# A change to a kernel

A Trainium2 kernel in raw Bass. Each change is traced through the code before it is run; then its result is given, and at the end why.

## The inputs

From the reference program:

~~~python
D_MODEL = 1024
BATCH = 1
SEQ = 512
DEPTH = 2
N_MIXERS = 2
EPS = 1e-6
POOL_WINDOWS = (2, 4, 8, 16)
N_POOL_GROUPS = len(POOL_WINDOWS)
POOL_GROUP_DIM = D_MODEL // N_POOL_GROUPS
HEAD_DIM = 64
N_HEADS = D_MODEL // HEAD_DIM
D_ATTN = N_HEADS * HEAD_DIM
ATTN_PATTERNS = ((128, 1), (512, 4), (2048, 16))
N_ATTN_GROUPS = len(ATTN_PATTERNS)
HEAD_GROUPS = tuple(N_HEADS // N_ATTN_GROUPS + (1 if g < N_HEADS % N_ATTN_GROUPS else 0) for g in range(N_ATTN_GROUPS))
ROPE_THETA = 10000.0
D_FF = -(-8 * D_MODEL // (3 * 256)) * 256
N_POOL_LAYERS = (DEPTH + 1) // 2
N_ATTN_LAYERS = DEPTH // 2
NEG_INF = -1e30
MIX_WIDTH = D_MODEL
SGU_CHUNK = 128
SGU_WIDTH = MIX_WIDTH // 2
SGU_GROUPS = 4
SGU_GROUP_DIM = SGU_WIDTH // SGU_GROUPS
ATT_WIDTH = MIX_WIDTH - SGU_WIDTH
ATT_HEAD_DIM = 64
ATT_HEADS = ATT_WIDTH // ATT_HEAD_DIM
IDX_HEADS = 4
IDX_HEAD_DIM = 64
TOPK_MAX = 256
ROPE_THETA_2 = 500000.0
ROPE_FRACTION = 4
D_FF_2 = 2816
Q_BLOCK = 128
RMS_EPS = 1e-6
def setup_inputs(seed=0):
    out = dict(first_inputs(seed))
    for name, value in second_inputs(seed + 1).items():
        if name != "x":
            out[name + "_2"] = value
    return out
def setup_inputs(seed=0):
    import zlib
    import numpy as np
    out = dict(_drawn_inputs(seed))
    spreads = {}
    factors = {'ada_b_2': 3.999,
     'norm_ffn1_2': 8.0,
     'norm_mix_2': 6.584,
     'sgu_b_2': 8.0,
     'norm_ffn2_2': 8.0,
     'final_norm_2': 2.73}
    for name, (base, spread) in spreads.items():
        noise = np.random.default_rng([zlib.crc32(name.encode()), seed]).standard_normal(out[name].shape)
        drawn = base * np.exp(spread * noise) if base else spread * noise
        out[name] = __import__('jax').numpy.asarray(drawn.astype(out[name].dtype))
    for name, factor in factors.items():
        out[name] = (out[name] * factor).astype(out[name].dtype)
    return out
~~~

## The kernel

This version passes the check below. Parts that the changes do not touch are left out, as marked.

~~~python
from contextlib import ExitStack
import numpy as np
import concourse.bass as bass
from concourse import mybir
P = 128
S = 512
D = 1024
KC = D // P
NB = S // P
DFF = 2816
NF = DFF // P
HD = 64
# ... lines 13 to 20 left out
FR = mybir.dt.float32r
# ... lines 22 to 78 left out
def two_pi_parts():
    left, parts = 2.0 * np.pi, []
    for bits in (9, 9, 9):
        e = np.floor(np.log2(left))
        step = 2.0 ** (e - bits + 1)
        c = np.floor(left / step) * step
# ... lines 85 to 88 left out
def program(nc, x, norm_mix, norm_ffn, norm_final, pool_w_in, pool_w_group, pool_scale, pool_w_out,
# ... lines 90 to 92 left out
    with ExitStack() as ctx:
# ... lines 94 to 96 left out
        def place(name, shape, dt=F32, at=None):
            size = int(np.prod(shape[1:])) * 4
            if at is None:
                at = cursor[0]
                cursor[0] += (size + 31) // 32 * 32
                assert cursor[0] <= arena_at + 212480, (name, cursor[0] - arena_at)
            return nc.alloc_sbuf_tensor_at(name, shape, dt, offset=at)
        xT = place("xT", [P, KC, S])
        h_hi = place("h_hi", [P, KC, S], FR)
        h_lo = place("h_lo", [P, KC, S], FR)
        raw = place("raw", [P, RAW, SLAB])
        w_hi = place("w_hi", [P, SPL, SLAB], FR)
        w_lo = place("w_lo", [P, SPL, SLAB], FR)
# ... lines 110 to 115 left out
        diag_hi = place("diag_hi", [P, NB, P], FR, at=sq_at)
        diag_lo = place("diag_lo", [P, NB, P], FR, at=sq_at + S * 4)
        turn_hi = place("turn_hi", [P, 2, P], FR)
        ones_r = place("ones_r", [P, P], FR)
        sd4 = place("sd4", [P, 4, NB])
        work_at = cursor[0]
        work = place("work", [P, 4, S])
# ... lines 123 to 131 left out
        reg = cursor[0]
        REG_END = reg + 2 * NF * S * 4
        assert REG_END <= arena_at + 212480, REG_END - arena_at
        ident, upper = squares[:, 0, :], squares[:, 3, :]
        act_hi = place("act_hi", [P, NF, S], FR, at=reg)
        act_lo = place("act_lo", [P, NF, S], FR, at=reg + NF * S * 4)
        def layout(prefix, items):
            at, got = reg, {}
# ... lines 140 to 144 left out
        x_nat = place("x_nat", [P, NB, D], at=reg + 8 * S * 4)
        vrows = place("vrows", [P, P], at=reg + 16 * S * 4)
        brows = place("brows", [P, 2, P], at=reg + 16 * S * 4 + 512)
        uP = place("uP", [P, 8, S], at=ada_at)
        p_hi = place("p_hi", [P, 8, S], FR, at=reg + 8 * S * 4)
        p_lo = place("p_lo", [P, 8, S], FR, at=reg + 8 * S * 4 + NF * S * 4)
        winA = place("winA", [P, 2, S], at=reg + 17 * S * 4)
        pP = place("pP", [P, 2, S], at=reg + 19 * S * 4)
        BF = mybir.dt.bfloat16
        side = {"st_hi": place("st_hi", [P, 2, S], FR, at=ada_at), "st_lo": place("st_lo", [P, 2, S], FR, at=ada_at + 2 * S * 4),
# ... lines 155 to 158 left out
                "PTh": place("probsT_hi", [P, 2, PT_BLOCKS * P], FR, at=ada_at + 2 * S * 4),
                "PTl0": place("probsT_lo0", [P, PT_BLOCKS * P], FR, at=ada_at + 2 * S * 4 + 2 * PT_BLOCKS * P * 4)}
        assert 2 * S * 4 + 3 * PT_BLOCKS * P * 4 <= 12 * S * 4
        sel = place("sel", [P, 16, HD], FR, at=work_at + 2 * S * 4)
        def head_layout(prefix, n, more):
            got = layout(prefix, [("qTh", [P, n, S], FR), ("qTl", [P, n, S], FR), ("kTh", [P, n, S], FR),
                                  ("kTl", [P, n, S], FR)] + more)
            got["oT"] = place(prefix + "oT", [P, n, S], at=reg)
            got["fine"] = place(prefix + "fine", [P, 6, NB, 16], at=reg + 2 * n * S * 4)
            got["cTh"] = place(prefix + "cTh", [P, S], FR, at=reg + 3 * n * S * 4)
            got["cTl"] = place(prefix + "cTl", [P, S], FR, at=reg + (3 * n + 1) * S * 4)
            return got | side
        a1 = head_layout("a1_", 8, [("vN", [P, NB, 8 * P], F32), ("masks", [P, 3, TRI[NB]], BF), ("nmx", [P, 64], F32),
                                    ("den", [P, 64], F32)])
        a1["PTl1"] = place("a1_probsT_lo1", [P, PT_BLOCKS * P], FR, at=reg + 32 * S * 4)
        SCORE_AT = reg + (16 + 4 + 6 + 4 + 4) * S * 4
        a2 = head_layout("a2_", 4, [
            ("vNh", [P, NB, 4 * P], FR),
            ("iqTh", [P, 2, S], FR), ("iqTl", [P, 2, S], FR), ("ikTh", [P, 1, S], FR), ("ikTl", [P, 1, S], FR),
            ("uT", [P, 4, S], F32), ("vaN", [P, NB, 512], F32),
            ("score", [P, TRI[NB]], F32), ("causal", [P, TRI[NB]], BF), ("masks", [P, 1, TRI[NB]], BF),
            ("sguw", [P, 4, P], F32), ("wT", [P, 4, P], F32), ("bbc", [P, 4, P], F32),
            ("nmx", [P, 32], F32), ("den", [P, 32], F32), ("wi", [P, NB, 4], F32),
            ("m8", [P, 3, 8], F32)])
        a2["vNl"] = place("a2_vNl", [P, NB, 4 * P], FR, at=reg + 20 * S * 4)
        a2["PTl1"] = place("a2_probsT_lo1", [P, PT_BLOCKS * P], FR, at=SCORE_AT)
        assert PT_BLOCKS * P * 4 <= TRI[NB] * 6
        yT = place("yT", [P, KC, S], at=reg)
        y_nat = place("y_nat", [P, NB, D], at=reg + KC * S * 4)
        bank = [ctx.enter_context(nc.psum_tensor(f"bank{i}", [P, S], F32)) for i in range(8)]
        def sem(name):
            return ctx.enter_context(nc.semaphore(name))
        s_const = sem("consts_loaded")
        s_vecs = sem("vectors_loaded")
        s_xin = [sem(f"x_block{b}_loaded") for b in range(NB)]
        s_load = [sem(f"slab_loaded_slot{j}") for j in range(RAW)]
        s_ik2 = sem("index_weights_loaded")
        s_hi = sem("slab_hi_ready")
        s_lo = sem("slab_lo_ready")
        s_used = sem("slab_used_by_pe")
        s_x = sem("x_chunk_ready")
        s_sq = sem("square_ready")
# ... lines 201 to 206 left out
        s_hhi = sem("h_hi_ready")
        s_hlo = sem("h_lo_ready")
        s_actT = sem("tile_out_by_act")
# ... lines 210 to 239 left out
        s_wT = sem("sgu_w_ready")
# ... lines 241 to 245 left out
        s_sgu = sem("sgu_out_ready")
# ... lines 247 to 302 left out
        V0 = [0, 8, 12]
        ACT0 = {"pool": 0} | {f: 8 + NF * f for f in range(6)}
        ATT = [dict(nh=16, u0=0, h0=0, b=a1), dict(nh=8, u0=64, h0=16, b=a2), dict(nh=8, u0=96, h0=24, b=a2)]
        for t in ATT:
            t["nu"] = 4 * t["nh"]
        AT0, DT0, a, d = {}, {}, 0, 0
        for name in N0:
            AT0[name], DT0[name] = a, d
            if name == "pool_in":
                a += 8
            elif name.startswith("ffn"):
                a += NF
# ... lines 315 to 321 stand in the diff
        @block.sync
        def _(sp):
            def load(nb, src, i=0, shape=None):
                if nb >= RAW:
                    sp.wait_ge(s_lo, nb - RAW + 1 + 4 * i)
                dst = raw[:, nb % RAW, :].rearrange("p (k c) -> p k c", c=shape)
                return sp.dma_start(dst, src).then_inc(s_load[nb % RAW], 16)
            for b in range(NB):
                sp.dma_start(x_nat[:, b, :], x[0, b * P:(b + 1) * P, :]).then_inc(s_xin[b], 16)
            def load_list(name, srcs, c):
                for j, src in enumerate(srcs):
                    load(N0[name] + j, src, shape=c)
# ... lines 334 to 379 left out
        def _(pool):
# ... lines 381 to 410 left out
            def project_lo(m):
                nb = N0[f"proj{m}"]
                for n in range(nb + POOL_LO[0], nb + POOL_LO[1]):
# ... lines 414 to 416 left out
                    nc.gpsimd.tensor_tensor(w_lo[:, n % SPL, :], raw[:, n % RAW, :], w_hi[:, n % SPL, :].bitcast(F32),
                                            ALU.subtract).then_inc(s_lo, 1)
# ... lines 419 to 434 left out
        def _(act):
            steps = [0]
            def link(ins):
                steps[0] += 1
                ins.then_inc(s_act, 1)
                act.wait_ge(s_act, steps[0])
            def split_hi(nb, i=0):
                if nb >= n_slabs:
                    return
                act.wait_ge(s_load[nb % RAW], 16 * (nb // RAW + 1) + 16 * i)
                for m in (1, 2):
                    if nb == N0[f"proj{m}"] + 2:
                        act.wait_ge(s_ik2, 32 * m)
                if nb >= SPL:
                    act.wait_ge(s_used, nb - SPL + 1 + 4 * i)
                nc.scalar.activation(w_hi[:, nb % SPL, :], raw[:, nb % RAW, :], ACT.Copy).then_inc(s_hi, 1)
# ... lines 451 to 461 left out
            def norm_tail(q, hname, shift):
# ... lines 463 to 465 left out
                if q in LATE:
                    split_hi(N0[LATE[q]] + 1)
# ... lines 468 to 470 left out
                for k in range(KC):
                    act.wait_ge(s_htmp, HT0[hname] + k + 1)
                    if shift is None:
                        nc.scalar.activation(h_hi[:, k, :], work[:, k % 4, :], ACT.Copy).then_inc(s_hhi, 1)
                    else:
                        if k == 0:
                            act.wait_ge(s_mod, 18 if shift < 72 else 36)
                        nc.scalar.activation(h_hi[:, k, :], work[:, k % 4, :], ACT.Identity,
                                             bias=mod[:, shift + k:shift + k + 1]).then_inc(s_hhi, 1)
# ... lines 480 to 482 left out
            def ffn(f, q_next):
                nb, at, dt, aa = N0[f"ffn{f}"], AT0[f"ffn{f}"], DT0[f"ffn{f}"], ACT0[f]
                with act.Fori(0, NF // 2) as i:
                    split_hi(nb + 2, i)
                    split_hi(nb + 3, i)
                    for c in range(2):
                        act.wait_ge(s_used, nb + 2 + 4 * i)
                        nc.scalar.activation(work[:, c, :], bank[c][:], ACT.Silu).then_inc(s_actT, 1)
                    split_hi(nb + 4, i)
                    split_hi(nb + 5, i)
                    for c in range(2):
                        act.wait_ge(s_dveT, dt + c + 1 + 2 * i)
                        nc.scalar.activation(act_hi[:, bass.ds(i * 2 + c, 1), :], work[:, 2 + c:3 + c, :], ACT.Copy).then_inc(s_ahi, 1)
                for s in range(22):
                    if s < 21:
                        split_hi(nb + 44 + s + 2)
# ... lines 499 to 506 left out
            def out_phase(name, q_next):
                nb = N0[name]
                for j in range(4):
                    split_hi(nb + 2 * j + 2)
                    if j < 3:
                        split_hi(nb + 2 * j + 3)
                    residual_squares(q_next, (2 * j, 2 * j + 1))
            def out_rest(name, q_next):
                nb = N0[name]
                split_hi(nb + 5)
                for j in range(4):
                    if j < 3:
                        split_hi(nb + 6 + j)
                    residual_squares(q_next, (2 * j, 2 * j + 1))
            def project(m, groups, bufs):
                nb, at = N0[f"proj{m}"], AT0[f"proj{m}"]
                n, tile, staged = nb, 0, 0
                rotated = 0
                def relus(x0):
                    for x in (x0, x0 + 1):
# ... lines 527 to 530 left out
                        nc.scalar.activation(work[:, x % 2, 0:n], bank[6 + x % 2][:, 0:n], ACT.Relu).then_inc(s_relu, 1)
                turning = []
                for g, (slabs, tiles) in enumerate(groups + [(0, [])]):
                    if m and g == 3:
                        act.wait_ge(s_iw, m)
                        nc.scalar.activation(bufs["wi"][:].rearrange("p b h -> p (b h)"), bank[6][:, 0:16], ACT.Copy)\
                            .then_inc(s_wi, 1)
                    for j in range(slabs):
                        if m and 7 <= 2 * g + j <= 12:
                            relus(2 * (2 * g + j - 7))
                        split_hi(n + 2 + j)
                    n += slabs
                    for kind, idx in turning:
                        if kind == "v":
                            aux = bank[4 + (staged - len(turning) + turning.index((kind, idx))) % 2]
                            act.wait_ge(s_postmm, PO0[m] + staged - len(turning) + turning.index((kind, idx)) + 1)
                            nc.scalar.activation(bufs["vNh"][:, :, idx * P:(idx + 1) * P], aux[:].rearrange("p (b d) -> p b d", d=P),
                                                 ACT.Copy).then_inc(s_vh, 1)
                            continue
                        act.wait_ge(s_rot, RO0[m] + rotated + 1)
                        if kind == "ik":
                            nc.scalar.activation(bufs["ikTh"][HD:P, 0, :], bufs["rot"][0:HD, rotated % 2, :], ACT.Copy)
                            nc.scalar.activation(bufs["ikTh"][0:HD, 0, :], bufs["rot"][0:HD, rotated % 2, :], ACT.Copy)\
                                .then_inc(s_roth, 1)
                        else:
                            nc.scalar.activation(bufs[kind + "Th"][:, idx, :], bufs["rot"][:, rotated % 2, :], ACT.Copy)\
# ... lines 557 to 559 left out
                    for kind, idx in tiles:
                        act.wait_ge(s_used, n)
                        src = bank[2 * (g % 2) + idx % 2][:]
                        if kind == "u":
                            nc.scalar.activation(bufs["uT"][:, idx, :], src, ACT.Gelu).then_inc(s_actT, 1)
# ... lines 565 to 567 left out
                        if kind in ROTATED:
                            if kind == "ik":
                                rows = slice(HD, HD + IDX_HEADS)
                                nc.scalar.activation(bufs["score"][rows, 0:S], src[rows, :], ACT.Copy).then_inc(s_iwT, 1)
                            nc.scalar.activation(bufs["st_hi"][:, staged % 2, :], src, ACT.Copy).then_inc(s_actT, 1)
                        else:
                            nc.scalar.activation(bufs["st_v"][:, staged % 2, :], src,
                                                 ACT.Gelu if kind == "va" else ACT.Copy).then_inc(s_actT, 1)
                        staged += 1
            def mix(m):
# ... lines 578 to 581 left out
                def probs_hi(u):
# ... lines 583 to 587 left out
                    nc.scalar.activation(dst, bank[2 + u % 2][:, 0:(b + 1) * P].rearrange("p (n q) -> p n q", q=P), ACT.Copy)\
                        .then_inc(s_pth, 1)
                def o_out(h):
                    act.wait_ge(s_pv, h0 + h + 1)
                    rows = slice(HD * (h % 2), HD * (h % 2) + HD)
                    nc.scalar.activation(b_["oT"][rows, h // 2, :], bank[4][0:HD, :], ACT.Copy).then_inc(s_o, 1)
                for u in range(nu):
                    n = (u % 4 + 1) * P
                    act.wait_ge(s_masked, u0 + u + 1)
                    if u >= 2:
                        act.wait_ge(s_tr, u0 + u - 1)
                    nc.scalar.activation(b_["P"][:, u % 2, 0:n], bank[SCORE_BANKS[u % 3]][:, 0:n], ACT.Exp, scale=-1.0,
                                         bias=b_["nmx"][:, u:u + 1], accum_out=b_["den"][:, u:u + 1]).then_inc(s_exp, 1)
                    if u:
# ... lines 602 to 620 stand in the diff
                nc.scalar.activation(b_["cTh"][0:nh, :], bank[6][0:nh, :], ACT.Copy).then_inc(s_ch, 1)
                for n in range(nh // 2):
                    act.wait_ge(s_on, OT0[m] + n + 2)
                    nc.scalar.activation(h_hi[:, 4 + n, :], work[:, n % 2, :], ACT.Copy).then_inc(s_hhi, 1)
            def attention(m):
                t = ATT[m]
                u0, b_, nu, nh = t["u0"], t["b"], t["nu"], t["nh"]
                v_per_unit = nh // 8
                act.wait_ge(s_post, PO0[m] + (24 if m == 0 else 19))
                def probs_hi(u):
                    h, b = u // 4, u % 4
                    act.wait_ge(s_tr, u0 + u + 1)
# ... lines 633 to 635 left out
                    nc.scalar.activation(dst, bank[2 + u % 2][:, 0:(b + 1) * P].rearrange("p (n q) -> p n q", q=P), ACT.Copy)\
                        .then_inc(s_pth, 1)
                def o_out(h):
                    act.wait_ge(s_pv, t["h0"] + h + 1)
                    rows = slice(HD * (h % 2), HD * (h % 2) + HD)
                    nc.scalar.activation(b_["oT"][rows, h // 2, :], bank[4 + h % 2][0:HD, :], ACT.Copy).then_inc(s_o, 1)
                for u in range(nu):
                    b = u % 4
                    n = (b + 1) * P
                    if u < 4:
                        for c in range(v_per_unit * u, v_per_unit * (u + 1)):
                            nc.scalar.activation(h_hi[:, c + (4 if m else 0), :].rearrange("p (b d) -> p b d", d=P),
                                                 b_["vN"][:, :, c * P:(c + 1) * P], ACT.Copy).then_inc(s_vh, 1)
# ... lines 649 to 662 left out
                nc.scalar.activation(b_["cTh"][0:nh, :], bank[6][0:nh, :], ACT.Copy).then_inc(s_ch, 1)
                for n in range(nh // 2):
                    act.wait_ge(s_on, OT0[m] + n + 2)
                    nc.scalar.activation(h_hi[:, n + (4 if m else 0), :], work[:, n % 2, :], ACT.Copy).then_inc(s_hhi, 1)
# ... lines 667 to 680 left out
            split_hi(0)
            split_hi(1)
            residual_squares(0, range(8))
            act.wait_ge(s_setup, 1)
            link(nc.scalar.activation(vec[:], bank[4][:, 0:N_VEC], ACT.Copy))
            nc.scalar.activation(adab[:], bank[5][:, 0:2 * N_MOD * KC], ACT.Copy)
# ... lines 687 to 689 left out
            def pool_hi(j):
                for n, c in enumerate((6 - 2 * j, 7 - 2 * j)):
                    act.wait_ge(s_win, 2 * j + n + 1)
                    nc.scalar.activation(p_hi[:, c, :], pP[:, n, :], ACT.Copy).then_inc(s_phi, 1)
            for j in range(4):
                split_hi(nb + 2 * j + 2)
                split_hi(nb + 2 * j + 3)
                for c in (6 - 2 * j, 7 - 2 * j):
                    act.wait_ge(s_used, nb + 2 * j + 2)
                    nc.scalar.activation(uP[:, c, :], bank[2 * (j % 2) + c % 2][:], ACT.Copy).then_inc(s_actT, 1)
# ... lines 700 to 703 left out
            for j in range(2):
                split_hi(nb + j + 2)
# ... lines 706 to 734 left out
        def _(dve):
            steps = [0]
            V = nc.vector
            def link(ins):
                steps[0] += 1
                ins.then_inc(s_dve, 1)
                dve.wait_ge(s_dve, steps[0])
            def split_lo(nb, i=0):
                if nb >= n_slabs:
                    return
                dve.wait_ge(s_hi, nb + 1 + 4 * i)
                V.tensor_tensor(w_lo[:, nb % SPL, :], raw[:, nb % RAW, :], w_hi[:, nb % SPL, :].bitcast(F32),
                                ALU.subtract).then_inc(s_lo, 1)
# ... lines 748 to 754 left out
            def norm_tail(q, hname, gains, shift=None):
# ... lines 756 to 759 left out
                link(V.tensor_copy(hi.bitcast(FR), inv))
                V.tensor_tensor(lo, inv, hi, ALU.subtract)
# ... lines 762 to 764 left out
                if q in LATE:
                    split_lo(N0[LATE[q]] + 1)
# ... lines 767 to 775 left out
                for k in range(KC + 1):
                    if k < KC:
                        if k >= 4:
                            dve.wait_ge(s_hlo, base + k - 3)
                        V.scalar_tensor_tensor(out=work[:, k % 4, :], in0=xT[:, k, :], scalar=gains[:, k:k + 1],
                                               in1=rstd[:], op0=ALU.mult, op1=ALU.mult).then_inc(s_htmp, 1)
                    if k:
                        c = k - 1
                        dve.wait_ge(s_hhi, base + c + 1)
                        sh = 0.0 if shift is None else mod[:, shift + c:shift + c + 1]
                        V.scalar_tensor_tensor(out=h_lo[:, c, :], in0=work[:, c % 4, :], scalar=sh,
                                               in1=h_hi[:, c, :].bitcast(F32), op0=ALU.add, op1=ALU.subtract)\
                            .then_inc(s_hlo, 1)
# ... lines 789 to 791 left out
            def ffn(f, q_next, gate):
                nb, at, dt, aa = N0[f"ffn{f}"], AT0[f"ffn{f}"], DT0[f"ffn{f}"], ACT0[f]
# ... lines 794 to 806 left out
                def body(i, ada):
                    split_lo(nb + 2, i)
                    if ada:
                        ada_half(i, 0)
                    split_lo(nb + 3, i)
                    if ada:
                        ada_half(i, 1)
                    split_lo(nb + 4, i)
                    split_lo(nb + 5, i)
                    dve.wait_ge(s_alo, aa + 2 * i)
                    for c in range(2):
                        dve.wait_ge(s_used, nb + 4 + 4 * i)
                        dve.wait_ge(s_actT, at + c + 1 + 2 * i)
                        V.tensor_tensor(work[:, 2 + c, :], work[:, c, :], bank[2 + c][:], ALU.mult).then_inc(s_dveT, 1)
                    for c in range(2):
                        dve.wait_ge(s_ahi, aa + c + 1 + 2 * i)
                        V.tensor_tensor(act_lo[:, bass.ds(i * 2 + c, 1), :], work[:, 2 + c:3 + c, :],
                                        act_hi[:, bass.ds(i * 2 + c, 1), :].bitcast(F32), ALU.subtract).then_inc(s_alo, 1)
# ... lines 825 to 845 left out
                for s in range(22):
                    if s < 21:
                        split_lo(nb + 44 + s + 2)
# ... lines 849 to 871 left out
            def out_phase(name, q_next, gate):
                nb, dt = N0[name], DT0[name]
                for j in range(4):
                    split_lo(nb + 2 * j + 2)
                    if j < 3:
                        split_lo(nb + 2 * j + 3)
# ... lines 878 to 883 left out
            def rope_tables(m, step):
                pi = float(np.float32(3.1415925))
                r, ang, t, pos = (side["ang"][:, j, :] for j in range(4))
                if step == 0:
# ... lines 888 to 891 left out
                j, quarter = (0, 0.25) if step <= 2 else (1, 0.0)
                if step % 2:
# ... lines 894 to 906 left out
            def project(m, groups, bufs):
# ... lines 908 to 911 left out
                def posts(tiles):
                    for kind, idx in tiles:
# ... lines 914 to 916 left out
                        if m and kind == "v":
                            dve.wait_ge(s_vh, V0[m] + idx + 1)
                            v = slice(idx * P, (idx + 1) * P)
                            V.tensor_tensor(bufs["vNl"][:, :, v], aux[:].rearrange("p (b d) -> p b d", d=P),
                                            bufs["vNh"][:, :, v].bitcast(F32), ALU.subtract).then_inc(s_post, 1)
# ... lines 922 to 936 left out
                        if kind == "ik":
                            V.tensor_tensor(bufs["ikTl"][HD:P, 0, :], rot[0:HD, :], bufs["ikTh"][0:HD, 0, :].bitcast(F32), ALU.subtract)
                            V.tensor_tensor(bufs["ikTl"][0:HD, 0, :], rot[0:HD, :], bufs["ikTh"][0:HD, 0, :].bitcast(F32),
                                            ALU.subtract).then_inc(s_post, 1)
                        else:
                            V.tensor_tensor(bufs[kind + "Tl"][:, idx, :], rot, bufs[kind + "Th"][:, idx, :].bitcast(F32),
                                            ALU.subtract).then_inc(s_post, 1)
                def take_rotated(g, tiles, first):
                    for c, (kind, idx) in enumerate(tiles):
# ... lines 946 to 951 left out
                        dve.wait_ge(s_actT, AT0[f"proj{m}"] + first + c + 1)
                        V.tensor_tensor(bufs["st_lo"][:, j % 2, :], src, bufs["st_hi"][:, j % 2, :].bitcast(F32), ALU.subtract)
# ... lines 954 to 962 left out
                def index_sums(x0):
                    for x in (x0, x0 + 1):
# ... lines 965 to 972 left out
                        V.scalar_tensor_tensor(out=w, in0=work[:, x % 2, 0:(b + 1) * P], scalar=bufs["wi"][:, b, h:h + 1],
                                               in1=bufs["causal"][:, TRI[b]:TRI[b + 1]] if h == 0 else w,
                                               op0=ALU.mult, op1=ALU.add).then_inc(s_idx, 1)
                for g, (slabs, tiles) in enumerate(groups):
                    for j in range(slabs):
# ... lines 978 to 980 left out
                        if not m or not POOL_LO[0] <= n + 2 + j - nb < POOL_LO[1]:
                            if m and n + 2 + j == nb + POOL_LO[1]:
                                dve.wait_ge(s_lo, n + 2 + j)
                            split_lo(n + 2 + j)
# ... lines 985 to 995 left out
                    if m and g == 2:
                        dve.wait_ge(s_wtr, m)
                        V.tensor_tensor(bufs["wT"][:], bank[7][:].rearrange("p (g t) -> p g t", t=P),
                                        upper.unsqueeze(1).to_broadcast([P, 4, P]), ALU.mult).then_inc(s_wT, 1)
# ... lines 1000 to 1005 left out
            def topk_round(bufs, blocks):
                for b in blocks:
                    ins = V.max(bufs["m8"][:, b - 1, :], bufs["score"][:, TRI[b]:TRI[b + 1]])
                    steps[0] += 1
                    ins.then_inc(s_dve, 1)
                for n, b in enumerate(blocks):
                    dve.wait_ge(s_dve, steps[0] - len(blocks) + 1 + n)
                    w = bufs["score"][:, TRI[b]:TRI[b + 1]]
                    ins = V.match_replace(out=w, in_to_replace=bufs["m8"][:, b - 1, :], in_values=w, imm_value=TAKEN)
                    ins.then_inc(s_dve, 1)
                steps[0] += len(blocks)
                dve.wait_ge(s_dve, steps[0])
            def sgu(m, bufs, g):
                dve.wait_ge(s_sgumm, 4 * (m - 1) + g + 1)
                dve.wait_ge(s_actT, AT0[f"proj{m}"] + 20 + g)
                dst = work[:, 2 + g % 2, :]
                if g >= 2:
                    dve.wait_ge(s_hlo, H0[f"attn{m}"] + g - 1)
                mixed = bank[5 + 2 * (g % 2)]
                link(V.tensor_tensor(dst.rearrange("p (n t) -> p n t", t=P), mixed[:].rearrange("p (n t) -> p n t", t=P),
                                     bufs["bbc"][:, g:g + 1, :].to_broadcast([P, NB, P]), ALU.add))
                V.tensor_tensor(dst, dst, bufs["uT"][:, g, :], ALU.mult).then_inc(s_sgu, 1)
            def sgu_lo(m, g):
                dve.wait_ge(s_hhi, H0[f"attn{m}"] + g + 1)
                V.tensor_tensor(h_lo[:, g, :], work[:, 2 + g % 2, :], h_hi[:, g, :].bitcast(F32), ALU.subtract).then_inc(s_hlo, 1)
            def mix(m, gate):
                t = ATT[m]
                u0, bufs, nu, nh = t["u0"], a2, t["nu"], t["nh"]
                nb, out = N0[f"proj{m}"] + 21, N0[f"out{m}"]
                def mask_scores(u):
                    b = u % 4
                    n = (b + 1) * P
                    dve.wait_ge(s_scmm, u0 + u + 1)
                    scores = bank[SCORE_BANKS[u % 3]][:, 0:n]
                    V.tensor_tensor_reduce(out=scores, in0=scores,
                                           in1=bufs["masks"][:, 0, TRI[b]:TRI[b + 1]], scale=-(HD ** -0.5), scalar=3e38,
                                           op0=ALU.add, op1=ALU.min, accum_out=bufs["nmx"][:, u:u + 1]).then_inc(s_masked, 1)
                def probs_lo(u):
                    h, b = u // 4, u % 4
                    dve.wait_ge(s_pth, u0 + u + 1)
                    hi = bufs["PTh"][:, h % 2, :].rearrange("p (n q) -> p n q", q=P)[:, b:b + 3 * b + 1:3, :]
                    lo = bufs[f"PTl{h % 2}"][:].rearrange("p (n q) -> p n q", q=P)[:, b:b + 3 * b + 1:3, :]
                    V.tensor_tensor(lo, bank[2 + u % 2][:, 0:(b + 1) * P].rearrange("p (n q) -> p n q", q=P),
                                    hi.bitcast(F32), ALU.subtract).then_inc(s_pt, 1)
                def add_part(c):
                    if c % 2 == 0:
                        dve.wait_ge(s_even, 8 * (m - 1) + c // 2 + 1)
                    else:
                        dve.wait_ge(s_used, out + c // 2 + 1)
                    V.scalar_tensor_tensor(out=xT[:, c, :], in0=bank[5 + 2 * (c % 2)][:], scalar=gate[:, c:c + 1],
                                           in1=xT[:, c, :], op0=ALU.mult, op1=ALU.add).then_inc(s_part, 1)
                for u in range(3):
                    mask_scores(u)
                for u in range(nu):
# ... lines 1060 to 1078 stand in the diff
                add_part(7)
                den = bufs["den"][:, 0:nu].rearrange("p (h b) -> p b h", b=NB)
                dve.wait_ge(s_exp, u0 + nu)
                V.reciprocal(bufs["fine"][:, 5, :, 0:nh], den).then_inc(s_on, 1)
                dve.wait_ge(s_ch, m + 1)
                V.tensor_tensor(bufs["cTl"][0:nh, :], bank[6][0:nh, :], bufs["cTh"][0:nh, :].bitcast(F32), ALU.subtract).then_inc(s_cl, 1)
                dve.wait_ge(s_o, t["h0"] + nh)
                base = H0[f"attn{m}"]
                for n in range(nh // 2 + 1):
                    if n < nh // 2:
                        dve.wait_ge(s_otr, OT0[m] + n + 2)
                        if n >= 2:
                            dve.wait_ge(s_hlo, base + 4 + n - 1)
                        V.tensor_tensor(work[:, n % 2, :], bufs["oT"][:, n, :], bank[7 - n % 2][:], ALU.mult).then_inc(s_on, 1)
                    if n:
                        c = 4 + n - 1
                        dve.wait_ge(s_hhi, base + c + 1)
                        V.tensor_tensor(h_lo[:, c, :], work[:, (n - 1) % 2, :], h_hi[:, c, :].bitcast(F32), ALU.subtract)\
                            .then_inc(s_hlo, 1)
            def out_rest(name, q_next, gate):
                nb, e = N0[name], 8 * (int(name[3:]) - 1) + 4
                split_lo(nb + 5)
                for j in range(4):
                    if j < 3:
                        split_lo(nb + 6 + j)
# ... lines 1104 to 1112 left out
            def attention(m):
# ... lines 1114 to 1124 left out
                def probs_lo(u):
# ... lines 1126 to 1129 left out
                    V.tensor_tensor(lo, bank[2 + u % 2][:, 0:(b + 1) * P].rearrange("p (n q) -> p n q", q=P),
                                    hi.bitcast(F32), ALU.subtract).then_inc(s_pt, 1)
# ... lines 1132 to 1134 left out
                for u in range(nu):
                    if u < 4:
                        for c in range(v_per_unit * u, v_per_unit * (u + 1)):
                            dve.wait_ge(s_vh, V0[m] + c + 1)
                            cc = c
                            V.tensor_tensor(h_lo[:, cc, :].rearrange("p (b d) -> p b d", d=P), bufs["vN"][:, :, c * P:(c + 1) * P],
                                            h_hi[:, cc, :].bitcast(F32).rearrange("p (b d) -> p b d", d=P), ALU.subtract)\
# ... lines 1142 to 1147 left out
                    if u == nu - 8:
                        dve.wait_ge(s_hlo, H0[f"attn{m}"])
# ... lines 1150 to 1154 left out
                if m == 0:
                    least, ex, wsum, tot = F[:, 2, :, 0:1], F[:, 1], F[:, 3, :, 0:3], F[:, 4, :, 0:1]
                    link(V.tensor_reduce(least, nmx, AX_X, ALU.min))
                    V.tensor_tensor(F[:, 0], least.to_broadcast([P, NB, 16]), nmx, ALU.subtract).then_inc(s_aw, 1)
# ... lines 1159 to 1175 left out
                V.tensor_tensor(bufs["cTl"][0:nh, :], bank[6][0:nh, :], bufs["cTh"][0:nh, :].bitcast(F32), ALU.subtract).then_inc(s_cl, 1)
                dve.wait_ge(s_o, t["h0"] + nh)
                c0, base = 4 if m else 0, H0[f"attn{m}"]
                for n in range(nh // 2 + 1):
                    if n < nh // 2:
                        dve.wait_ge(s_otr, OT0[m] + n + 2)
                        if n >= 2:
                            dve.wait_ge(s_hlo, base + c0 + n - 1)
                        V.tensor_tensor(work[:, n % 2, :], bufs["oT"][:, n, :], bank[7 - n % 2][:], ALU.mult).then_inc(s_on, 1)
                    if n:
                        c = c0 + n - 1
                        dve.wait_ge(s_hhi, base + c + 1)
                        V.tensor_tensor(h_lo[:, c, :], work[:, (n - 1) % 2, :], h_hi[:, c, :].bitcast(F32), ALU.subtract)\
                            .then_inc(s_hlo, 1)
# ... lines 1190 to 1198 left out
            split_lo(0)
            split_lo(1)
# ... lines 1201 to 1206 left out
            def window(j):
                g = 3 - j
                for n, c in enumerate((6 - 2 * j, 7 - 2 * j)):
                    t = 2 * j + n
                    dve.wait_ge(s_actT, t + 1)
# ... lines 1212 to 1214 left out
                    for step in range(g + 1):
                        sh, dst = 2 ** step, winA[:, step % 2, :]
# ... lines 1217 to 1222 left out
                    V.scalar_tensor_tensor(out=pP[:, n, :], in0=src, scalar=1.0 / POOL_WINDOWS[g], in1=uP[:, c, :],
                                           op0=ALU.mult, op1=ALU.subtract).then_inc(s_win, 1)
                for n, c in enumerate((6 - 2 * j, 7 - 2 * j)):
                    dve.wait_ge(s_phi, 2 * j + n + 1)
                    V.tensor_tensor(p_lo[:, c, :], pP[:, n, :], p_hi[:, c, :].bitcast(F32), ALU.subtract).then_inc(s_plo, 1)
            for j in range(4):
                split_lo(nb + 2 * j + 2)
                split_lo(nb + 2 * j + 3)
# ... lines 1231 to 1234 left out
            for j in range(2):
                split_lo(nb + j + 2)
                for n, c in enumerate(range(4 - 4 * j, 8 - 4 * j)):
                    dve.wait_ge(s_ahi, 4 * j + n + 1)
                    r = VEC_ROWS["pool_scale"] + c
                    V.scalar_tensor_tensor(out=act_lo[:, c ^ 4, :], in0=bank[c][:], scalar=vec[:, r:r + 1],
                                           in1=act_hi[:, c ^ 4, :].bitcast(F32), op0=ALU.mult, op1=ALU.subtract).then_inc(s_alo, 1)
# ... lines 1242 to 1272 left out
        def _(pe):
# ... lines 1274 to 1318 left out
            def ffn(f, hname):
                nb, at, dt, aa = N0[f"ffn{f}"], AT0[f"ffn{f}"], DT0[f"ffn{f}"], ACT0[f]
                def body(i, ada, first=False):
                    if not first:
                        pe.wait_ge(s_actT, at + 2 * i)
                    pair(nb, (0, 1), h_hi, h_lo, (s_hlo, H0[hname]) if first else None, i)
                    if not first:
                        pe.wait_ge(s_dveT, dt + 2 * i)
                    pair(nb + 2, (2, 3), h_hi, h_lo, None, i)
# ... lines 1328 to 1380 left out
            def project(m, groups, bufs, hname):
                nb, at = N0[f"proj{m}"], AT0[f"proj{m}"]
# ... lines 1383 to 1387 left out
                def posts(tiles):
                    for kind, idx, tile in tiles:
# ... lines 1390 to 1394 left out
                        pe.wait_ge(s_actT, at + tile + 1)
# ... lines 1396 to 1415 left out
                for g, (slabs, tiles) in enumerate(groups):
# ... lines 1417 to 1421 left out
                    if g >= 2:
                        pe.wait_ge(s_actT, at + counts[g - 2])
                        pe.wait_ge(s_dveT2, RO0[m] + turned[g - 2])
                    if slabs == 2:
                        for half in range(2):
                            half_pair(n, half, (2 * (g % 2), 2 * (g % 2) + 1), h_hi, h_lo, (s_hlo, H0[hname]) if g == 0 else None)
                            if between is not None and half == 0:
                                if between == 0:
                                    pe.wait_ge(s_post, PO0[m] + 3)
                                    pe.wait_ge(s_wi, m)
                                    pe.wait_ge(s_wT, m)
                                index_scores(between)
                    else:
                        hi, lo = slab(n, P)
                        pe.wait_ge(s_lo, n + 1)
                        for k in range(KC):
                            ins = mm3(bank[2 * (g % 2)][:], hi[:, k, :], lo[:, k, :], h_hi[:, k, :], h_lo[:, k, :],
# ... lines 1439 to 1458 left out
            def mix(m):
# ... lines 1460 to 1463 left out
                pe.wait_ge(s_actT, AT0[f"out{m}"] - 2)
# ... lines 1465 to 1470 left out
                    mm3(bank[SCORE_BANKS[u % 3]][:, k], bufs["qTh"][r, h // 2, q], bufs["qTl"][r, h // 2, q],
                        bufs["kTh"][r, h // 2, k], bufs["kTl"][r, h // 2, k], True, True).then_inc(s_scmm, 1)
                def values(h):
                    c = h // 2
                    pe.wait_ge(s_pt, u0 + 4 * h + 4)
                    if h:
                        pe.wait_ge(s_o, t["h0"] + h)
                    for k in range(NB):
                        v = slice(c * P + HD * (h % 2), c * P + HD * (h % 2) + HD)
                        pt = slice(4 * k * P, 4 * k * P + (NB - k) * P)
                        ins = mm3(bank[4][0:HD, k * P:S], bufs["vNh"][:, k, v], bufs["vNl"][:, k, v],
# ... lines 1482 to 1489 stand in the diff
                                       bufs["wT"][:, g, :], start=True, stop=True)
                    ins.then_inc(s_sgumm, 1)
                def last_u(step):
                    n, c, j = nb + step // 8, step // 4 % 2, step % 4
# ... lines 1494 to 1501 stand in the diff
                    if step % 8 == 7:
                        ins.then_inc(s_used, 1)
                def first_part(step):
                    i, c, j = step // 8, step // 4 % 2, step % 4
                    n = out + i
                    hi, lo = slab(n, 256)
                    if step % 8 == 0:
                        pe.wait_ge(s_lo, n + 1)
                    if step == 0:
                        pe.wait_ge(s_hlo, H0[f"attn{m}"] + 4)
                        pe.wait_ge(s_sgu, 4 * m)
                    if i and j == 0:
                        pe.wait_ge(s_part, 8 * (m - 1) + 2 * i - 1 + c)
                    ins = mm3(bank[5 + 2 * c][:], hi[:, j, c * P:(c + 1) * P], lo[:, j, c * P:(c + 1) * P],
                              h_hi[:, j, :], h_lo[:, j, :], j == 0, j == 3)
                    if step % 8 == 3:
                        ins.then_inc(s_even, 1)
                    if step % 8 == 7:
                        ins.then_inc(s_used, 1)
                scores(0)
                scores(1)
                pe.wait_ge(s_relu, 12 * m)
# ... lines 1524 to 1531 stand in the diff
                        pe.wait_ge(s_pt, u0 + u - 1)
                    for k in range(u % 4 + 1):
                        ins = T.transpose(bank[2 + u % 2][:, k * P:(k + 1) * P], bufs["P"][:, u % 2, k * P:(k + 1) * P], ident)
# ... lines 1535 to 1542 stand in the diff
                pe.wait_ge(s_hlo, H0[f"attn{m}"] + 4)
                pe.wait_ge(s_on, OT0[m] + 1)
                for b in range(NB):
                    ins = T.transpose(bank[6][0:nh, b * P:(b + 1) * P], bufs["fine"][:, 5, b, 0:nh], ident)
                ins.then_inc(s_otr, 1)
                pe.wait_ge(s_sel, m + 1)
                pe.wait_ge(s_cl, m + 1)
                pe.wait_ge(s_part, 8 * m)
                for n in range(nh // 2):
                    if n >= 2:
                        pe.wait_ge(s_on, OT0[m] + n)
                    pick = sel[0:nh, 2 * n:2 * n + 2, :].rearrange("p h d -> p (h d)")
                    T.matmul(bank[7 - n % 2][:], pick, bufs["cTh"][0:nh, :], start=True, stop=False)
                    T.matmul(bank[7 - n % 2][:], pick, bufs["cTl"][0:nh, :], start=False, stop=True).then_inc(s_otr, 1)
            def out_rest(m):
# ... lines 1558 to 1560 left out
                for i in range(4):
# ... lines 1562 to 1565 left out
                    for c in range(2):
                        for j in range(4):
                            if i == 0 and c == 0:
                                pe.wait_ge(s_hlo, H0[f"attn{m}"] + 4 + j + 1)
                            ins = mm3(bank[2 * (i % 2) + c][:], hi[:, j, c * P:(c + 1) * P], lo[:, j, c * P:(c + 1) * P],
                                      h_hi[:, 4 + j, :], h_lo[:, 4 + j, :], j == 0, j == 3)
# ... lines 1572 to 1574 left out
            def attention(m):
# ... lines 1576 to 1579 left out
                pe.wait_ge(s_actT, AT0[f"out{m}"])
# ... lines 1581 to 1588 left out
                def values(h):
# ... lines 1590 to 1594 left out
                    for k in range(NB):
                        v = slice(k * P + HD * (h % 2), k * P + HD * (h % 2) + HD)
                        cc, pt = c + (4 if m else 0), slice(4 * k * P, 4 * k * P + (NB - k) * P)
                        ins = mm3(bank[4 + h % 2][0:HD, k * P:S], h_hi[:, cc, v], h_lo[:, cc, v],
# ... lines 1599 to 1647 left out
            for j in range(4):
                if j >= 2:
                    pe.wait_ge(s_actT, 2 * (j - 1))
                pair(nb + 2 * j, (2 * (j % 2), 2 * (j % 2) + 1), h_hi, h_lo, (s_hlo, H0["n0"]) if j == 0 else None)
            nb = N0["group"]
            pe.wait_ge(s_spread, 1)
            for j in range(2):
                if j:
                    pe.wait_ge(s_actT, 8)
# ... lines 1657 to 1674 left out
            out_phase("out0", h_hi, h_lo, (s_hlo, H0["attn0"]), [(s_pt, ATT[1]["u0"]), (s_exp, ATT[1]["u0"])])
# ... lines 1676 to 1720 left out
~~~

## The check

Each version is built for the chip and then run in the instruction-level simulator with its race detector on. The run must end, and the outputs must be finite and agree with the reference within bounds. A version can fail by a data race, a semaphore race, a deadlock, NaN or inf, wrong values, a read of memory that it has not written, or a refusal by the build. The simulator fills memory that was never written with NaN and refuses most reads of bytes that still belong to an earlier tile.

## Change 1, to the kernel above

~~~diff
--- before.py
+++ after.py
@@ -315,7 +315,11 @@
                 d += NF
             elif name.startswith("proj"):
                 a += sum(len(t) for _, t in (A1_GROUPS if name == "proj0" else A2_GROUPS))
-        FILL = {u: ("u", 2 * u) for u in range(8)} | {u: ("out", 2 * (u - 16)) for u in range(16, 32)}
+        FILL = {u: ("u", range(2 * (u - 4), 2 * (u - 3))) for u in range(4, 12)}
+        FILL |= {u: ("out", range(2 * (u - 18), 2 * (u - 17))) for u in range(18, 28)}
+        FILL |= {u: ("out", range(20 + 3 * (u - 28), 23 + 3 * (u - 28))) for u in range(28, 32)}
+        SGU_UNIT = (1, 2, 13, 14)
+        PART_UNIT = {20: 0, 22: 1, 24: 2, 26: 3, 28: 4, 30: 5, 31: 6}
         PO0 = [0, 24, 24 + 19]
         RO0 = [0, 16, 16 + 11]
         block = ctx.enter_context(nc.Block())
@@ -602,19 +606,19 @@
                         probs_hi(u - 1)
                     if u % 4 == 2 and u >= 4:
                         o_out(u // 4 - 1)
-                    if u == 4:
+                    if u == 8:
                         split_hi(out)
-                    if u == 8:
+                    if u == 12:
                         split_hi(out + 1)
                         for idx in (2, 3):
                             act.wait_ge(s_used, nb + 2)
                             nc.scalar.activation(b_["uT"][:, idx, :], bank[3 + 2 * (idx - 1)][:], ACT.Gelu).then_inc(s_actT, 1)
-                    if 10 <= u < 14:
-                        g = u - 10
+                    if u - 1 in SGU_UNIT:
+                        g = SGU_UNIT.index(u - 1)
                         act.wait_ge(s_sgu, 4 * (m - 1) + g + 1)
                         nc.scalar.activation(h_hi[:, g, :], work[:, 2 + g % 2, :], ACT.Copy).then_inc(s_hhi, 1)
-                    if u in (20, 24, 28):
-                        split_hi(out + (u - 20) // 4 + 2)
+                    if u in (22, 26, 30):
+                        split_hi(out + (u - 22) // 4 + 2)
                 probs_hi(nu - 1)
                 o_out(nh - 1)
                 act.wait_ge(s_otr, OT0[m] + 1)
@@ -1060,19 +1064,19 @@
                     if u + 3 < nu:
                         mask_scores(u + 3)
                     probs_lo(u)
-                    if u == 5:
+                    if u == 9:
                         dve.wait_ge(s_lo, out)
                         split_lo(out)
-                    if u == 9:
+                    if u == 13:
                         split_lo(out + 1)
-                    if 11 <= u < 15:
-                        sgu_lo(m, u - 11)
-                    if 9 <= u < 13:
-                        sgu(m, bufs, u - 9)
-                    if u >= 18 and u % 2 == 0:
-                        add_part((u - 18) // 2)
-                    if u in (21, 25, 29):
-                        split_lo(out + (u - 21) // 4 + 2)
+                    if u - 2 in SGU_UNIT:
+                        sgu_lo(m, SGU_UNIT.index(u - 2))
+                    if u in SGU_UNIT:
+                        sgu(m, bufs, SGU_UNIT.index(u))
+                    if u in PART_UNIT:
+                        add_part(PART_UNIT[u])
+                    if u in (23, 27, 31):
+                        split_lo(out + (u - 23) // 4 + 2)
                     if u == nu - 8:
                         dve.wait_ge(s_hlo, H0[f"attn{m}"] + 4)
                         V.tensor_copy(sel[0:nh, 0:nh, :], ident[0:nh, 0:nh].unsqueeze(2).to_broadcast([nh, nh, HD])).then_inc(s_sel, 1)
@@ -1482,8 +1486,10 @@
                                   bufs["PTh"][:, h % 2, pt], bufs[f"PTl{h % 2}"][:, pt], k == 0, k == NB - 1)
                     ins.then_inc(s_pv, 1)
                 def sgu(g):
-                    pe.wait_ge(s_actT, AT0[f"out{m}"])
+                    if g == 0:
+                        pe.wait_ge(s_wT, m)
                     if g >= 2:
+                        pe.wait_ge(s_actT, AT0[f"out{m}"])
                         pe.wait_ge(s_sgu, 4 * (m - 1) + g - 1)
                     for b in range(NB):
                         ins = T.matmul(bank[5 + 2 * (g % 2)][:, b * P:(b + 1) * P], bufs["vaN"][:, b, g * P:(g + 1) * P],
@@ -1494,8 +1500,8 @@
                     hi, lo = slab(n, 256)
                     if step % 8 == 0:
                         pe.wait_ge(s_lo, n + 1)
-                        if step == 0:
-                            pe.wait_ge(s_wT, m)
+                    if step in (0, 4):
+                        pe.wait_ge(s_sgu, 4 * (m - 1) + step // 4 + 1)
                     k = 4 * (step // 8) + j
                     ins = mm3(bank[5 + 2 * c][:], hi[:, j, c * P:(c + 1) * P], lo[:, j, c * P:(c + 1) * P],
                               h_hi[:, k, :], h_lo[:, k, :], k == 0, k == KC - 1)
@@ -1524,8 +1530,8 @@
                 scores(2)
                 for u in range(nu):
                     if u in FILL:
-                        what, step = FILL[u]
-                        for s in (step, step + 1):
+                        what, steps = FILL[u]
+                        for s in steps:
                             last_u(s) if what == "u" else first_part(s)
                     pe.wait_ge(s_exp, u0 + u + 1)
                     if u >= 2:
@@ -1535,8 +1541,8 @@
                     ins.then_inc(s_tr, 1)
                     if u + 3 < nu:
                         scores(u + 3)
-                    if 9 <= u < 13:
-                        sgu(u - 9)
+                    if u in SGU_UNIT:
+                        sgu(SGU_UNIT.index(u))
                     if u % 4 == 1 and u >= 5:
                         values(u // 4 - 1)
                 values(nh - 1)
~~~

### Trace

1. The hunks in order:
 - FILL: the "u" steps move to units 4..11. The "out" steps go two per unit in 18..27 and three per unit in 28..31. SGU_UNIT is (1, 2, 13, 14), and PART_UNIT maps units 20..31 to parts 0..6.
 - ACT `mix`: `split_hi(out)` moves to u=8, and `split_hi(out + 1)` with the gelus of banks 5 and 7 moves to u=12. The `h_hi[:, g, :]` copies move to units 2, 3, 14, 15, and later splits to 22, 26, 30.
 - DVE `mix`: the splits move to 9, 13, 23, 27, 31. `sgu` moves to 1, 2, 13, 14, `sgu_lo` (h_lo) to 3, 4, 15, 16, and `add_part` (xT, banks 5/7, s_part) to PART_UNIT.
 - PE `sgu`: s_wT is waited at g=0, and the s_actT wait now applies only to g>=2.
 - PE `last_u`: s_wT is dropped, and steps 0 and 4 wait for s_sgu.
 - PE loop: the step ranges and the units of `sgu` change.

2. FILL counts. Unit 4 gives steps 0,1 and unit 11 gives 14,15, so all sixteen u steps are covered. Unit 18 gives out steps 0,1 and unit 27 gives 18,19. Unit 28 gives 20..22, unit 29 23..25, unit 30 26..28 and unit 31 29..31. All 32 appear once, in order.

3. Do banks 5 and 7 survive between sgu 0/1 and last_u? PE `sgu(0)` writes bank 5 at u=1 and `sgu(1)` writes bank 7 at u=2. The DVE add reads `mixed` and is linked; the multiply that follows increments s_sgu. `last_u` step 0 (bank 5) waits for 4(m-1)+1 and step 4 (bank 7) for 4(m-1)+2. Both bank reuses are closed by those waits. For g=2,3 the wait `s_actT, AT0[f"out{m}"]` covers ACT's gelus, which read the banks at u=12. PE reaches it at u=13, and ACT's gelus need only slab nb+1, finished at u=11. That side closes.

4. Is s_wT still covered? wT is now first read by `sgu(0)`, which waits for it. The queue carries the later ones.

5. Who still needs h_hi and h_lo when the first SGU results are stored? `last_u` computes `mm3(... h_hi[:, k, :], h_lo[:, k, :], k == 0, k == KC - 1)` with `k = 4 * (step // 8) + j`. The steps run:
 - step 0, k=0, unit 4
 - step 1, k=1, unit 4
 - step 4, c=1, k=0, unit 6
 - step 5, c=1, k=1, unit 6
 - step 15, k=7, unit 11
 These chunks are the normed input of the projection. ACT now runs `nc.scalar.activation(h_hi[:, g, :], work[:, 2 + g % 2, :], ACT.Copy)` for g=0 at u=2 and g=1 at u=3, behind only `s_sgu`. DVE runs `sgu_lo(m, 0)` at u=3 and `sgu_lo(m, 1)` at u=4, behind only `s_hhi`. Previously the u steps ended at unit 7 and the first such copy came at ACT unit 10.

6. Are these overwrites at least ordered with the reads? For h_hi[:, 0] the copy precedes exp(3) on ACT, a strict FIFO queue by the Trainium skill's PSUM page. PE waits for `s_exp, u0+u+1` at u=3, so PE's step 0 reads SGU data in place of the input. For h_hi[:, 1] ACT copies in iteration 3, after exp(3). PE's unit 4 starts its FILL before waiting for exp(4). Step 0 waits for s_lo nb+1 and s_sgu >= 4(m-1)+1; step 1 waits for nothing more. No printed wait makes ACT's copy into chunk 1 precede or follow PE's step 1 read.

7. The same test on h_lo. DVE `sgu_lo(m, 0)` at u=3 follows `probs_lo(3)`, which needs ACT iteration 4. ACT in iteration 4 waits for s_masked and s_tr, nothing from last_u. PE's step 0 at u=4 reads h_lo[:, 0] with waits on s_lo and s_sgu, and s_hlo is not among them. The next s_hlo wait on PE is in `first_part` step 0, unit 18. So a DVE write and a PE read of h_lo[:, 0] have no order in either direction. This is an SBUF hazard with no semaphore between two independent engines, which the Trainium skill's architecture page calls a real hazard.

8. Could ACT's or DVE's copy be held by a wait elsewhere? The copy needs `work[:, 2 + g % 2]` from DVE `sgu(0)` at u=1, whose waits are s_sgumm and s_actT at `AT0[proj]+20+g`. The g<2 case carries no s_hlo wait, and none of these is raised by last_u. Nothing delays the writes until s_used nb+2.

9. Slab splits: with two slots for w_hi (SPL is in omitted lines), `split_hi(out)` at ACT u=8 needs slab nb, used at PE step 7, unit 7. `split_hi(out+2)` at 22 needs out step 7, unit 21; that at 26 needs step 15, unit 25; that at 30 needs step 23, unit 29. These follow in order.

10. Parts: PE waits for `8 * (m - 1) + 2 * i - 1 + c` when j=0 and i>0. Step 8 (unit 22) needs one part, from DVE 20. Step 12 (24) needs two, from 22. Step 16 (26) needs three, from 24. Step 20 (28) needs four, from 26. Step 24 (29) needs five, from 28. Step 28 falls in unit 30 and needs six, but `add_part(5)` is DVE unit 30, after `probs_lo(30)`. That waits for s_pth of unit 30, so for ACT's `probs_hi(30)`. Its input is PE's transpose of unit 30, issued after that FILL. The s_tr wait in mix's probs_hi is in left-out lines, but attention's copy prints it. This is a cycle: a hang at unit 30.

11. Ranking: three faults stand. The unordered h_hi[:, 1] and h_lo[:, 0] accesses come at unit 4 of the first `mix`, on every schedule since no semaphore path exists. The wrong operand would show only in final outputs. The hang comes at unit 30, much later. The race detector should meet the unit 4 conflict first, so the forecast is a data race, with the hang as the second candidate.

Verdict before the run: it fails with a data race (chance of passing: 2 in 100).

### Result

The version failed with a data race.

~~~text
RaceCondition: Single-core race (core 0)
WRITE(h_hi_50) without proper synchronization with prior op READ(h_hi_50) which is PE instruction #7600, but this WRITE is only synchronized with PE instructions through #7587.
Prior Instruction I-13468 :  PE Matmult out=[dt.float32@bank5_set:[[512, 128], [1, 512]]] in=[dt.float32r@h_hi_50_set+512:[[4096, 128], [1, 512]], dt.float32r@w_lo_54_set+1280:[[2048, 128], [1, 128]]] start_tensor_calc=False stop_tensor_calc=False tile_size=(128, 128) tile_position=(0, 0) 
Current Instruction I-2670 : ACT Activation wait:S[sgu_out_ready]>=2 out=[dt.float32r@h_hi_50_set+512:[[4096, 128], [1, 512]]] in=[dt.float32@work_64_set+1536:[[2048, 128], [1, 512]], 0, 1, 0] func=ActivationFunctionType.Copy  update:S[h_hi_ready]++1
~~~

## Trying a fix

Step 6 found it: I-2670 stores SGU chunk 1 (`+512`) behind only `sgu_out_ready>=2`, while PE #7600 reads it; ACT is synchronized through #7587. Stores must follow `last_u`, so they move behind ACT's `s_used, nb + 2`. Step 10's hang needs part 5 at unit 29.

~~~diff
--- before.py
+++ after.py
@@ -320,5 +320,5 @@
         FILL |= {u: ("out", range(20 + 3 * (u - 28), 23 + 3 * (u - 28))) for u in range(28, 32)}
         SGU_UNIT = (1, 2, 13, 14)
-        PART_UNIT = {20: 0, 22: 1, 24: 2, 26: 3, 28: 4, 30: 5, 31: 6}
+        PART_UNIT = {20: 0, 22: 1, 24: 2, 26: 3, 28: 4, 29: 5, 31: 6}
         PO0 = [0, 24, 24 + 19]
         RO0 = [0, 16, 16 + 11]
@@ -614,6 +614,6 @@
                             act.wait_ge(s_used, nb + 2)
                             nc.scalar.activation(b_["uT"][:, idx, :], bank[3 + 2 * (idx - 1)][:], ACT.Gelu).then_inc(s_actT, 1)
-                    if u - 1 in SGU_UNIT:
-                        g = SGU_UNIT.index(u - 1)
+                    if 12 <= u < 16:
+                        g = u - 12
                         act.wait_ge(s_sgu, 4 * (m - 1) + g + 1)
                         nc.scalar.activation(h_hi[:, g, :], work[:, 2 + g % 2, :], ACT.Copy).then_inc(s_hhi, 1)
@@ -1070,6 +1070,6 @@
                     if u == 13:
                         split_lo(out + 1)
-                    if u - 2 in SGU_UNIT:
-                        sgu_lo(m, SGU_UNIT.index(u - 2))
+                    if 13 <= u < 17:
+                        sgu_lo(m, u - 13)
                     if u in SGU_UNIT:
                         sgu(m, bufs, SGU_UNIT.index(u))
~~~

ACT now stores chunks 0 and 1 at units 12 and 13, after the `s_used` wait; DVE's h_lo stores follow through `s_hhi`. At DVE 13 and 14 each `sgu_lo` precedes the `sgu` that reuses its work slot. Part 5 at DVE 29 needs step 23 of PE unit 29 and precedes step 28 of unit 30. The remaining risk is the early `sgu(0)` and `sgu(1)`, whose vaN and bank 5 ordering likely rests on left-out waits. Chance of passing: 88 in 100.

The patched version passed the check.

The run confirms that the patched version is ordered and right in the simulator; it was not run on a chip. The patch cures the fault: the first two SGU stores now follow the last `last_u` read. It gives up those early stores, so `work[:, 2:4, :]` holds their results until units 12 to 14; the early `sgu` matmuls stay. No run tested the `PART_UNIT` hunk alone. The forecast's vaN remark guessed at left-out waits.

## Why change 1 failed

The deciding rule is the message's: a write must be synchronized with a prior read. Before the change, ACT's `act.wait_ge(s_used, nb + 2)`, in front of the gelus, stood ahead of the first SGU copy in its queue, and DVE's `sgu_lo` inherited that order through `s_hhi`.

A chip would be harmed: the projection would multiply SGU data, and the Trainium skill's architecture page calls unsynchronized access a real hazard.

The trace in hindsight. The forecast was right. Step 6 decided it and named the reported pair, chunk 1 against step 1.

Step 5 is false where it puts `sgu_lo(m, 1)` "behind only `s_hhi`". On DVE it also follows `probs_lo(4)`, whose data need transpose 4, issued after unit 4's FILL. It therefore follows step 1's read, but no printed wait orders it against step 5's read at unit 6.

Step 10's hang rests on the left-out `s_tr` wait in mix's `probs_hi`. Its count holds: step 28 is in unit 30 and needs six parts, while `add_part(5)` stood at DVE unit 30. No run reached it. The patched version has part 5 at unit 29 and keeps part 6 at unit 31. Step 9 guessed two slots for SPL. The message settles step 6 for chunk 1. Step 6's chunk 0, where the read is ordered but meets the wrong data, and step 7's h_lo[:, 0] pair were not reported.

To carry over. When a stage's output stores are moved ahead of another stage in the same buffer, list the last read of each chunk by the stage now running later. Then find the waits and queue order that put each store after that read; a wait on the store's own input does so only where that input is itself made after the read.
